# Order of expert matmuls, combines and row products in the steady-state expert loop of the tensor and vector engines

A Trainium2 kernel in raw Bass, reviewed for correctness before it was run.

## The reference

~~~python
import jax
import jax.numpy as jnp
from jax import lax
import numpy as np
D_MODEL = 1024
BATCH = 1
SEQ = 512
DEPTH = 1
RET_HEADS = 4
RET_DK = 256
RET_DV = 512
RET_QK = RET_HEADS * RET_DK
RET_V = RET_HEADS * RET_DV
RET_CHUNK = 128
ROPE_BASE = 10000.0
LRU_WIDTH = 1536
LRU_BLOCKS = 8
LRU_BLOCK = LRU_WIDTH // LRU_BLOCKS
CONV_WIDTH = 4
LRU_C = 8.0
N_GROUPS = 4
EXPERTS_PER_GROUP = 8
N_EXPERTS = N_GROUPS * EXPERTS_PER_GROUP
TOP_K = 2
D_EXPERT = 512
MOE_ROWS = 128
IN_WIDTHS = (RET_QK, RET_QK, RET_V, RET_V, LRU_WIDTH, LRU_WIDTH, 2 * D_MODEL)
LN_EPS = 1e-5
DEEPNORM_ALPHA = (2.0 * DEPTH) ** 0.25
DEEPNORM_BETA = (8.0 * DEPTH) ** -0.25
kernel_name = 'hybrid_retention_rglru_hmoe_deepnorm'
def _layer_norm(x, g, b):
    xf = x.astype(jnp.float32)
    mu = xf.mean(-1, keepdims=True)
    var = jnp.square(xf - mu).mean(-1, keepdims=True)
    return ((xf - mu) * lax.rsqrt(var + LN_EPS) * g + b).astype(x.dtype)
def _head_norm(t):
    mu = t.mean(-1, keepdims=True)
    var = jnp.square(t - mu).mean(-1, keepdims=True)
    return (t - mu) * lax.rsqrt(var + LN_EPS)
def _rotary(t):
    S = t.shape[1]
    half = t.shape[-1] // 2
    inv = ROPE_BASE ** (-jnp.arange(half, dtype=jnp.float32) / half)
    ang = jnp.arange(S, dtype=jnp.float32)[:, None] * inv[None, :]
    cos = jnp.cos(ang)[None, :, None, :]
    sin = jnp.sin(ang)[None, :, None, :]
    t1, t2 = t[..., :half], t[..., half:]
    return jnp.concatenate([t1 * cos - t2 * sin, t1 * sin + t2 * cos], axis=-1)
def _retention(q, k, v):
    B, S, H, DK = q.shape
    DV = v.shape[-1]
    C = RET_CHUNK
    NC = S // C
    log_g = jnp.log1p(-(2.0 ** (-5.0 - jnp.arange(H, dtype=jnp.float32))))
    pos = jnp.arange(C, dtype=jnp.float32)
    diff = pos[:, None] - pos[None, :]
    causal = diff >= 0
    d_mask = jnp.where(causal[None], jnp.exp(log_g[:, None, None] * jnp.where(causal, diff, 0.0)[None]), 0.0)
    xi = jnp.exp(log_g[:, None] * (pos + 1.0)[None])
    zeta = jnp.exp(log_g[:, None] * (C - 1.0 - pos)[None])
    chunk_decay = jnp.exp(log_g * C)
    k = k * (DK ** -0.5)
    def to_chunks(t):
        return t.reshape(B, NC, C, H, t.shape[-1]).transpose(1, 0, 3, 2, 4)
    qc, kc, vc = to_chunks(q), to_chunks(k), to_chunks(v)
    def step(state, inp):
        qi, ki, vi = inp
        scores = jnp.einsum('bhnd,bhmd->bhnm', qi, ki) * d_mask
        inner = jnp.einsum('bhnm,bhme->bhne', scores, vi)
        cross = jnp.einsum('bhnd,bhde->bhne', qi, state) * xi[None, :, :, None]
        new_state = state * chunk_decay[None, :, None, None] + jnp.einsum(
            'bhmd,bhme->bhde', ki * zeta[None, :, :, None], vi)
        return new_state, inner + cross
    state0 = jnp.zeros((B, H, DK, DV), jnp.float32)
    _, out = lax.scan(step, state0, (qc, kc, vc))
    return out.transpose(1, 0, 3, 2, 4).reshape(B, S, H, DV)
def _causal_conv(u, w, b):
    out = lax.conv_general_dilated(
        u, w[:, None, :].astype(u.dtype), window_strides=(1,), padding=[(CONV_WIDTH - 1, 0)],
        dimension_numbers=('NWC', 'WIO', 'NWC'), feature_group_count=u.shape[-1])
    return out + b
def _rg_lru(u, w_r, b_r, w_i, b_i, lam):
    B, S, W = u.shape
    ub = u.reshape(B, S, LRU_BLOCKS, LRU_BLOCK)
    r = jax.nn.sigmoid(jnp.einsum('bsnc,ncd->bsnd', ub, w_r).reshape(B, S, W) + b_r)
    i = jax.nn.sigmoid(jnp.einsum('bsnc,ncd->bsnd', ub, w_i).reshape(B, S, W) + b_i)
    log_a = -LRU_C * r * jax.nn.softplus(-lam.astype(jnp.float32))
    a = jnp.exp(log_a)
    inp = jnp.sqrt(-jnp.expm1(2.0 * log_a)) * (i * u)
    def combine(left, right):
        a1, b1 = left
        a2, b2 = right
        return a1 * a2, a2 * b1 + b2
    _, h = lax.associative_scan(combine, (a, inp), axis=1)
    return h
def _hier_moe(x, w_group, b_group, w_exp_router, b_exp_router, w_e_gate, w_e_up, w_e_down):
    B, S, D = x.shape
    N = B * S
    xt = x.reshape(N, D)
    rows = jnp.arange(N)
    g_logits = (xt @ w_group + b_group).astype(jnp.float32)
    g_prob = jax.nn.softmax(g_logits, axis=-1)
    g_idx = jnp.argmax(g_logits, axis=-1)
    g_w = g_prob[rows, g_idx]
    e_logits = (xt @ w_exp_router + b_exp_router).astype(jnp.float32)
    e_logits = e_logits.reshape(N, N_GROUPS, EXPERTS_PER_GROUP)[rows, g_idx]
    top_v, top_i = lax.top_k(e_logits, TOP_K)
    weights = g_w[:, None] * jax.nn.softmax(top_v, axis=-1)
    expert = g_idx[:, None] * EXPERTS_PER_GROUP + top_i
    M = N * TOP_K
    flat_e = expert.reshape(M)
    flat_w = weights.reshape(M)
    flat_tok = jnp.repeat(rows, TOP_K)
    order = jnp.argsort(flat_e)
    se = flat_e[order]
    counts = jnp.zeros((N_EXPERTS,), jnp.int32).at[flat_e].add(1)
    padded = (counts + MOE_ROWS - 1) // MOE_ROWS * MOE_ROWS
    starts = jnp.cumsum(counts) - counts
    pad_ends = jnp.cumsum(padded)
    pad_starts = pad_ends - padded
    dest = pad_starts[se] + jnp.arange(M) - starts[se]
    n_groups_rows = -(-(M + N_EXPERTS * (MOE_ROWS - 1)) // MOE_ROWS)
    m_pad = n_groups_rows * MOE_ROWS
    row_tok = jnp.full((m_pad,), N, jnp.int32).at[dest].set(flat_tok[order])
    row_w = jnp.zeros((m_pad,), jnp.float32).at[dest].set(flat_w[order])
    group_e = jnp.minimum(
        jnp.searchsorted(pad_ends, jnp.arange(n_groups_rows) * MOE_ROWS, side='right'), N_EXPERTS - 1)
    x_rows = jnp.concatenate([xt, jnp.zeros((1, D), xt.dtype)], axis=0)[row_tok]
    x_rows = x_rows.reshape(n_groups_rows, MOE_ROWS, D)
    def expert_rows(args):
        xb, e = args
        h = jax.nn.silu(xb @ w_e_gate[e]) * (xb @ w_e_up[e])
        return h @ w_e_down[e]
    y_rows = lax.map(expert_rows, (x_rows, group_e)).reshape(m_pad, D)
    y = jax.ops.segment_sum(y_rows * row_w[:, None].astype(y_rows.dtype), row_tok, num_segments=N + 1)[:N]
    return y.reshape(B, S, D)
def _layer(x, w_in, b_merge, conv_w, conv_b, w_rg_r, b_rg_r, w_rg_i, b_rg_i, lru_lambda,
           w_ret_o, w_lru_o, w_out, ln1_g, ln1_b, w_group, b_group, w_exp_router, b_exp_router,
           w_e_gate, w_e_up, w_e_down, ln2_g, ln2_b):
    B, S, D = x.shape
    f32 = jnp.float32
    splits = [int(s) for s in np.cumsum(IN_WIDTHS)[:-1]]
    q, k, v, g, u_lru, gate_lru, gate_logits = jnp.split(x @ w_in, splits, axis=-1)
    q = _rotary(q.astype(f32).reshape(B, S, RET_HEADS, RET_DK))
    k = _rotary(k.astype(f32).reshape(B, S, RET_HEADS, RET_DK))
    v = v.astype(f32).reshape(B, S, RET_HEADS, RET_DV)
    ret = _head_norm(_retention(q, k, v)).reshape(B, S, RET_V)
    ret = (jax.nn.silu(g.astype(f32)) * ret).astype(x.dtype)
    u = _causal_conv(u_lru, conv_w, conv_b)
    h = _rg_lru(u.astype(f32), w_rg_r, b_rg_r, w_rg_i, b_rg_i, lru_lambda)
    lru = (jax.nn.gelu(gate_lru.astype(f32)) * h).astype(x.dtype)
    gates = jax.nn.sigmoid((gate_logits + b_merge).astype(f32)).astype(x.dtype)
    gate_ret, gate_rec = jnp.split(gates, 2, axis=-1)
    merged = gate_ret * (ret @ w_ret_o) + gate_rec * (lru @ w_lru_o)
    x = _layer_norm(DEEPNORM_ALPHA * x + merged @ w_out, ln1_g, ln1_b)
    moe = _hier_moe(x, w_group, b_group, w_exp_router, b_exp_router, w_e_gate, w_e_up, w_e_down)
    return _layer_norm(DEEPNORM_ALPHA * x + moe, ln2_g, ln2_b)
def setup_inputs(seed: int = 0) -> dict:
    key = jax.random.key(seed)
    ks = jax.random.split(key, 32)
    f32 = jnp.float32
    D = D_MODEL
    L = DEPTH
    sd = D ** -0.5
    beta = DEEPNORM_BETA
    def nrm(k, shape, scale):
        return jax.random.normal(k, shape, f32) * scale
    x = nrm(ks[0], (BATCH, SEQ, D), 1.0)
    w_in = jnp.concatenate([
        nrm(ks[1], (L, D, RET_QK), sd),
        nrm(ks[2], (L, D, RET_QK), sd),
        nrm(ks[3], (L, D, RET_V), sd * beta),
        nrm(ks[4], (L, D, RET_V), sd),
        nrm(ks[5], (L, D, LRU_WIDTH), sd),
        nrm(ks[6], (L, D, LRU_WIDTH), sd),
        nrm(ks[7], (L, D, 2 * D), sd)], axis=-1)
    b_merge = nrm(ks[8], (L, 2 * D), 0.01)
    conv_w = nrm(ks[9], (L, CONV_WIDTH, LRU_WIDTH), CONV_WIDTH ** -0.5)
    conv_b = nrm(ks[10], (L, LRU_WIDTH), 0.01)
    w_rg_r = nrm(ks[11], (L, LRU_BLOCKS, LRU_BLOCK, LRU_BLOCK), LRU_BLOCK ** -0.5)
    b_rg_r = nrm(ks[12], (L, LRU_WIDTH), 0.01)
    w_rg_i = nrm(ks[13], (L, LRU_BLOCKS, LRU_BLOCK, LRU_BLOCK), LRU_BLOCK ** -0.5)
    b_rg_i = nrm(ks[14], (L, LRU_WIDTH), 0.01)
    a_c = jax.random.uniform(ks[15], (L, LRU_WIDTH), f32, 0.9, 0.999)
    a0 = a_c ** (1.0 / LRU_C)
    lru_lambda = jnp.log(a0) - jnp.log1p(-a0)
    w_ret_o = nrm(ks[16], (L, RET_V, D), beta * RET_V ** -0.5)
    w_lru_o = nrm(ks[17], (L, LRU_WIDTH, D), beta * LRU_WIDTH ** -0.5)
    w_out = nrm(ks[18], (L, D, D), beta * sd)
    ln1_g = 1.0 + nrm(ks[19], (L, D), 0.01)
    ln1_b = nrm(ks[20], (L, D), 0.01)
    w_group = nrm(ks[21], (L, D, N_GROUPS), sd)
    b_group = nrm(ks[22], (L, N_GROUPS), 0.01)
    w_exp_router = nrm(ks[23], (L, D, N_EXPERTS), sd)
    b_exp_router = nrm(ks[24], (L, N_EXPERTS), 0.01)
    w_e_gate = nrm(ks[25], (L, N_EXPERTS, D, D_EXPERT), sd)
    w_e_up = nrm(ks[26], (L, N_EXPERTS, D, D_EXPERT), beta * sd)
    w_e_down = nrm(ks[27], (L, N_EXPERTS, D_EXPERT, D), beta * D_EXPERT ** -0.5)
    ln2_g = 1.0 + nrm(ks[28], (L, D), 0.01)
    ln2_b = nrm(ks[29], (L, D), 0.01)
    return {'x': x, 'w_in': w_in, 'b_merge': b_merge, 'conv_w': conv_w, 'conv_b': conv_b,
            'w_rg_r': w_rg_r, 'b_rg_r': b_rg_r, 'w_rg_i': w_rg_i, 'b_rg_i': b_rg_i,
            'lru_lambda': lru_lambda, 'w_ret_o': w_ret_o, 'w_lru_o': w_lru_o, 'w_out': w_out,
            'ln1_g': ln1_g, 'ln1_b': ln1_b, 'w_group': w_group, 'b_group': b_group,
            'w_exp_router': w_exp_router, 'b_exp_router': b_exp_router, 'w_e_gate': w_e_gate,
            'w_e_up': w_e_up, 'w_e_down': w_e_down, 'ln2_g': ln2_g, 'ln2_b': ln2_b}
def reference(x, w_in, b_merge, conv_w, conv_b, w_rg_r, b_rg_r, w_rg_i, b_rg_i, lru_lambda,
              w_ret_o, w_lru_o, w_out, ln1_g, ln1_b, w_group, b_group, w_exp_router, b_exp_router,
              w_e_gate, w_e_up, w_e_down, ln2_g, ln2_b):
    for l in range(DEPTH):
        x = _layer(x, w_in[l], b_merge[l], conv_w[l], conv_b[l], w_rg_r[l], b_rg_r[l], w_rg_i[l],
                   b_rg_i[l], lru_lambda[l], w_ret_o[l], w_lru_o[l], w_out[l], ln1_g[l], ln1_b[l],
                   w_group[l], b_group[l], w_exp_router[l], b_exp_router[l], w_e_gate[l], w_e_up[l],
                   w_e_down[l], ln2_g[l], ln2_b[l])
    return x
_drawn_inputs = setup_inputs
def setup_inputs(seed=0):
    import zlib
    import numpy as np
    out = dict(_drawn_inputs(seed))
    spreads = {}
    factors = {'b_merge': 8.0,
     'conv_b': 8.0,
     'w_rg_r': 3.251,
     'b_rg_r': 58.734,
     'b_rg_i': 29.144,
     'ln1_g': 4.825,
     'ln1_b': 5.105,
     'b_group': 8.0,
     'b_exp_router': 8.0,
     'ln2_g': 30.074,
     'ln2_b': 32.138}
    for name, (base, spread) in spreads.items():
        noise = np.random.default_rng([zlib.crc32(name.encode()), seed]).standard_normal(out[name].shape)
        drawn = base * np.exp(spread * noise) if base else spread * noise
        out[name] = jnp.asarray(drawn.astype(out[name].dtype))
    for name, factor in factors.items():
        out[name] = (out[name] * factor).astype(out[name].dtype)
    return out
~~~

## The kernel before

This version passed the check below.

Parts that the change does not touch are left out, as marked.

~~~python
from contextlib import ExitStack
import numpy as np
import concourse.bass as bass
from concourse import mybir
F32 = mybir.dt.float32
F32R = mybir.dt.float32r
BF16 = mybir.dt.bfloat16
I32, U32 = mybir.dt.int32, mybir.dt.uint32
ALU = mybir.AluOpType
ACT = mybir.ActivationFunctionType
AX = mybir.AxisListType.X
ds = bass.ds
P = 128
TOKENS, D = 512, 1024
TT = TOKENS // P
KD = D // P
HEADS, DK, DV = 4, 256, 512
WIDTH, BLOCK = 1536, 192
WT = WIDTH // P
GROUPS, PER_GROUP, EXPERTS, FE = 4, 8, 32, 512
OFF_Q, OFF_K, OFF_V = 0, HEADS * DK, 2 * HEADS * DK
OFF_G = OFF_V + HEADS * DV
OFF_U = OFF_G + HEADS * DV
OFF_GATE = OFF_U + WIDTH
OFF_MERGE = OFF_GATE + WIDTH
EPS = 1e-5
ALPHA = 2.0 ** 0.25
ROWS = 64
BLOCKS = TOKENS // ROWS
MAX_OVERFLOW = (2 * TOKENS) // ROWS - 1
LIST_COLS = BLOCKS * EXPERTS
OVER = (BLOCKS - 1) * EXPERTS
NO_ROW = 4096
NEAR = 4
# ... lines 35 to 38 left out
V_CONV_W, V_CONV_B, V_BR, V_BI, V_LAM, V_MERGE, V_ROWS = 0, 48, 60, 72, 84, 96, 112
RING = 4
U_LRU = 0
U_GREC = U_LRU + 24
U_LO = U_GREC + 8
U_QK0 = U_LO + 16
U_HEAD = U_QK0 + 4
U_LAST = U_HEAD + 48
U_GRET = U_LAST + 8
U_RET3 = U_GRET + 8
U_OUT = U_RET3 + 4
U_END = U_OUT + 8
MRING = 21
M_END = 6 * EXPERTS
LAST = EXPERTS - 1
# ... lines 54 to 81 left out
def layer(nc, io, out):
    ctx = ExitStack()
    with ctx:
        BASE = 16896
        ctx.enter_context(nc.sbuf_tensor("fence", [P, 53000], F32))
        def at(name, kb, shape, dt=F32):
            return nc.alloc_sbuf_tensor_at(name, shape, dt, offset=BASE + int(kb * 1024))
        def sem(name):
            return ctx.enter_context(nc.semaphore(name))
        bank = ctx.enter_context(nc.psum_tensor("bank", [P, 8, 512], F32))
# ... lines 92 to 132 left out
        xg = at("xg", 136, [P, D])
        ht, ht_last = at("ht", 201, [P, FE // P, ROWS]), at("ht_last", 202, [P, FE // P, ROWS])
        iota_t = at("iota_t", 142, [P, TOKENS])
        pick_last = at("pick_last", 130, [P, TOKENS], F32R)
# ... lines 137 to 190 left out
        x2_dram = nc.dram_tensor("x2_dram", [TOKENS, D], F32).ap()
        list_dram = nc.dram_tensor("list_dram", [ROWS * LIST_COLS, 1], I32).ap()
        list_w_dram = nc.dram_tensor("list_w_dram", [ROWS * LIST_COLS, 1], I32).ap()
# ... lines 194 to 460 left out
        def _(act):
# ... lines 462 to 707 left out
            act.wait_ge(ovf_ready, 1)
            ht_out(0, ht)
            act.wait_ge(first_ready, 1)
            for e in range(LAST - 1):
                gate_rows(gu_unit(e + 1), e + 1)
                xe_out(e + 2)
                y_high(down_unit(e), 1, y_hi, first_w[:, e:e + 1])
                ht_out(e + 1, ht)
            def rows_high(t):
                finished(gu_unit(LAST - 1))
# ... lines 718 to 729 left out
            with act.If(n_over > 0):
                with act.Fori(0, MAX_OVERFLOW) as j:
                    with act.If(n_over > j):
                        xe_out(j + EXPERTS)
                        gate_rows(6 * j + M_END, j + EXPERTS)
                        ht_out(j + EXPERTS, ht)
                        act.wait_ge(cur_w_ok, 2 * j + 2)
                        y_high(6 * j + (M_END + 4), 1, y_hi, cur_w[:, 0:1])
# ... lines 738 to 751 left out
        def _(dve):
# ... lines 753 to 1125 left out
            step.wait()
            best_group(early)
            biased(e_log, early, GROUPS, 36)
            step.wait()
            is_best(early)
            step.wait()
            marked_ids(early)
            step.wait()
            first_of_best(early)
            step.wait()
            other_groups(early)
            step.wait()
            mask(early)
            group_exponents(early)
            step.wait()
            best_two(early)
            step.wait()
            best_ids(early)
            step.wait()
            chosen(early)
            dve.wait_ge(routed, TT)
            biased(g_log, late, 0, GROUPS)
            step.wait()
            members(early)
            best_group(late)
            biased(e_log, late, GROUPS, 36)
            step.wait()
            is_best(late)
            step.wait()
            marked_ids(late)
            dve.wait_ge(members_ok, 1)
            dve.wait_ge(ranked, 1)
            places(early)
            step.wait()
            select(early)
            first_of_best(late)
            step.wait()
            other_groups(late)
            step.wait()
            mask(late)
            step.wait()
            best_two(late)
            group_exponents(late)
            step.wait()
            best_ids(late)
            b3 = best8[:, :].rearrange("p (t n) -> p n t", n=8)
            tt(diff, b3[:, 1, :], b3[:, 0, :], ALU.subtract).then_inc(exp_ok, 1)
            step.wait()
            chosen(late)
            step.wait()
            members(late)
            def per_pick(ap, n):
                return ap.unsqueeze(2).to_broadcast([P, 2 * TT, n])
            tt(ids[:, :, 0:EXPERTS], mem[:, :, :], per_pick(val_f[:, :], 32), ALU.mult).then_inc(ids_ok, 1)
            dve.wait_ge(exp_ok, 2)
            step(dve.tensor_reduce(red[:, :], exps_t, AX, ALU.add))
            step.wait()
            step(dve.scalar_tensor_tensor(red[:, :], diff, 1.0, red[:, :], ALU.add, ALU.mult))
            step.wait()
            step(dve.reciprocal(wts[:, 0:TT], red[:, :]))
            step.wait()
            step(tt(wts[:, TT:2 * TT], wts[:, 0:TT], diff, ALU.mult))
            step.wait()
            tt(ids[:, :, EXPERTS:2 * EXPERTS], mem[:, :, :], per_pick(wts[:, :], 32), ALU.mult).then_inc(ids_w_ok, 1)
            dve.wait_ge(ranked, 2)
            dve.wait_ge(members_ok, 2)
            places(late)
            step.wait()
            select(late)
            af = addr_f[:, :]
            exp_row = over_c[:, 0:32]
            for k in range(2):
                step(tt(prod[:, TT * k:TT * k + TT, :], mem[:, TT * k:TT * k + TT, :],
                        ranks, ALU.mult))
            step.wait()
            step(dve.tensor_reduce(af[:, 0:8], prod[:, :, :], AX, ALU.add))
            step.wait()
            tt(hot_r[:, :, :], iota_r[:, :].unsqueeze(1).to_broadcast([P, 2 * TT, ROWS]), per_pick(af[:, 0:8], ROWS), ALU.is_equal).then_inc(hot_r_ok, 1)
            dve.wait_ge(first_built, 1)
            dve.tensor_scalar(first_x[0:ROWS, :], bank[0:ROWS, 3, 0:EXPERTS], float(NO_ROW), None, ALU.add).then_inc(first_idx, 1)
            step(dve.tensor_scalar(first_t[:, :], bank[:, 3, 0:EXPERTS], float(NO_ROW), None, ALU.add))
            dve.tensor_copy(first_w[:, :], bank[:, 3, EXPERTS:2 * EXPERTS]).then_inc(first_ready, 1)
            step(tt(prod[:, :, :], mem[:, :, :], exp_row.unsqueeze(1).to_broadcast([P, 2 * TT, 32]), ALU.mult))
            step.wait()
            step(dve.tensor_reduce(af[:, 8:16], prod[:, :, :], AX, ALU.add))
            step.wait()
            rows_log, cols_log, exp_log = (n.bit_length() - 1 for n in (ROWS, LIST_COLS, EXPERTS))
            si, in_blk, blk = slot_i[:, 0:8], slot_i[:, 8:16], slot_i[:, 16:24]
            step(dve.tensor_copy(si, af[:, 0:8]))
            step.wait()
            step(dve.tensor_scalar(in_blk, si, ROWS - 1, cols_log, ALU.bitwise_and, ALU.logical_shift_left))
            step(dve.tensor_scalar(blk, si, rows_log, exp_log, ALU.logical_shift_right, ALU.logical_shift_left))
            step.wait()
            step(tt(si, in_blk, blk, ALU.add))
            step.wait()
            dve.scalar_tensor_tensor(addr[:, :], af[:, 8:16], -float(EXPERTS), si, ALU.add, ALU.add).then_inc(addr_ok, 1)
            total = bank[:, 7, 128:160]
            for b in range(BLOCKS - 1):
                step(dve.tensor_scalar(over[:, 32 * b:32 * b + 32], total, float(ROWS * (b + 1)), None, ALU.is_gt))
            step.wait()
            step(dve.memset(over_s[:, :], 0.0))
            step.wait()
            step(dve.tensor_tensor_scan(over_r[:, :], over[:, :], over_s[:, :], 0.0, ALU.add, ALU.add))
            step.wait()
            step(dve.tensor_copy(ovf_row[:, 32:33], over_r[:, OVER - 1:OVER]))
            step(tt(over_s[:, :], over_r[:, :], over[:, :], ALU.subtract))
            step.wait()
            step(dve.scalar_tensor_tensor(over_s[:, :], over_s[:, :], part[:, :], over[:, :], ALU.is_equal, ALU.mult))
            step.wait()
            step(tt(over_s[:, :], over_s[:, :], over_c[:, :], ALU.mult))
            step.wait()
            dve.tensor_reduce(ovf_col[:, :], over_s[:, :], AX, ALU.add).then_inc(ovf_ok, 1)
            def build_pick(dst, t_col):
                dve.tensor_scalar(dst[:, :], iota_t[:, :], t_col, None, ALU.is_equal).then_inc(pick_ok, 1)
            def gate_up_rows(s):
                dve.wait_ge(m_silu, s + 1)
                rows = h_rows[0:ROWS, :].rearrange("q (h b p) -> q h b p", b=2, p=P)
                tt(rows, bank[ROWS:P, 0, :].rearrange("q (h p b) -> q h b p", b=2, p=P), rows, ALU.mult).then_inc(h_ok, 1)
            gate_up_rows(0)
            dve.wait_ge(ovf_turned, 1)
            step(dve.tensor_copy(ovf_row[0:1, 0:16], bank[0:1, 7, 256:272]))
            step.wait()
            dve.tensor_scalar(ovf_row[0:1, 16:32], ovf_row[0:1, 0:16], EXPERTS - 1, None, ALU.bitwise_and).then_inc(ovf_ready, 1)
            def y_low(s, b, dst, high, w):
                dve.wait_ge(yhi_ok, s + 1)
                dve.scalar_tensor_tensor(stored_rows(dst[:, :]), by_rows(bank[:, b, :]), w, stored_rows(high[:, :].bitcast(F32)),
                                         ALU.mult, ALU.subtract).then_inc(ylo_ok, 1)
            def add_z(a, first=False, tiles=range(TT)):
                for t in tiles:
                    dve.wait_ge(z_made, a + (t + 1))
                    if not first:
                        dve.wait_ge(z_added, a + (t - 3))
                    z = x2[:, t, :].rearrange("p (b n) -> p b n", b=2)
                    tt(z, z, bank[:, 2:4, :] if t % 2 == 0 else bank[:, 6:8, :], ALU.add).then_inc(z_added, 1)
            dve.wait_ge(x2a_ok, TT)
            def rows_low(t):
                dve.wait_ge(x2_hi_ok, t + 1)
                dve.wait_ge(z_added, 4 * (LAST - 2) + t + 1)
                sub(x2_lo[:, t, :], x2[:, t, :], x2_hi[:, t, :]).then_inc(x2_split, 1)
            for e in range(LAST):
                if e:
                    add_z(4 * (e - 1), e == 1, (0, 1))
                if e == LAST - 1:
                    dve.wait_ge(m_done, gu_unit(LAST - 1) + 2)
                    step(dve.tensor_copy(ident_r[:, :], ident[:, :]))
                    step.wait()
                    rows_low(0)
                    rows_low(1)
                gate_up_rows(e + 1)
                if e:
                    add_z(4 * (e - 1), e == 1, (2, 3))
                build_pick(pick, first_t[:, e:e + 1])
                if e == LAST - 1:
                    rows_low(2)
                y_low(e, 1, y_lo, y_hi, first_w[:, e:e + 1])
            dve.wait_ge(h_turned, LAST + 1)
            build_pick(pick_last, first_t[:, LAST:LAST + 1])
            rows_low(3)
            y_low(LAST, 4, y_lo_last, y_hi_last, first_w[:, LAST:LAST + 1])
            dve.memset(mv[:, 0:1], EPS).then_inc(eps_set, 1)
            n_over = dve.value_load(ovf_row[0:1, 32:33], min_val=0, max_val=MAX_OVERFLOW)
            with dve.If(n_over > 0):
                dve.wait_ge(lists_in, 64)
                for t in range(TT):
                    dve.wait_ge(z_made, 4 * (LAST - 1) + t + 1)
                    dve.tensor_copy(x2[:, t, :].rearrange("p (b n) -> p b n", b=2), z_end[t]).then_inc(z_added, 1)
                with dve.Fori(0, MAX_OVERFLOW) as j:
                    with dve.If(n_over > j):
                        col = dve.value_load(ovf_row[0:1, ds(j, 1)], min_val=0, max_val=LIST_COLS - 1)
                        dve.tensor_copy(cur_t[:, :], lists[:, ds(col, 1)]).then_inc(cur_w_ok, 1)
                        dve.tensor_copy(cur_w[:, :], lists_w[:, ds(col, 1)].bitcast(F32)).then_inc(cur_w_ok, 1)
                        dve.wait_ge(cur_w_ok, 2 * j + 2)
                        build_pick(pick, cur_t[:, 0:1])
                        gate_up_rows(j + EXPERTS)
                        y_low(j + EXPERTS, 1, y_lo, y_hi, cur_w[:, 0:1])
                        add_z(4 * j + 4 * LAST)
                dve.wait_ge(z_redone, TT)
            dve.wait_ge(ln2_in, 32)
            for t in range(TT):
                mean, std, std_inv = stats[:, 12 * t + 1:12 * t + 2], stats[:, 12 * t + 3:12 * t + 4], stats[:, 12 * t + 4:12 * t + 5]
                halves = [slice(512 * c_, 512 * c_ + 512) for c_ in range(2)]
                dve.wait_ge(f_mean, t + 1)
                for c_, cols in enumerate(halves):
                    step(dve.scalar_tensor_tensor(x2[:, t, cols].rearrange("q (p b) -> q p b", b=NEAR), z_end[t][:, c_, :].rearrange("q (b p) -> q p b", b=NEAR),
                                                  mean, ln2[:, 0, cols].rearrange("q (p b) -> q p b", b=NEAR), ALU.add, ALU.mult))
                dve.wait_ge(f_std, t + 2)
                step(dve.reciprocal(std_inv, std))
                step.wait()
                for cols in halves:
                    dve.scalar_tensor_tensor(x2[:, t, cols], x2[:, t, cols], std_inv, ln2[:, 1, cols], ALU.mult, ALU.add).then_inc(f_ok, 1)
        @block.tensor
        def _(pe):
            def products(dst, pairs, first=True, last=True):
                n = len(pairs)
                for x, (sh, sl, mh, ml) in enumerate(pairs):
                    pe.matmul(dst, sh, mh, start=first and x == 0, stop=False)
                    pe.matmul(dst, sh, ml, start=False, stop=False)
                    ins = pe.matmul(dst, sl, mh, start=False, stop=last and x == n - 1)
                return ins
            def ready(u):
                pe.wait_ge(split_done, u.n + 1 + RING)
            def cols_unit(u, b):
                ready(u)
                for k in range(KD):
                    last = products(bank[:, b, :], [(w_hi[:, u.slot, P * k:P * k + P], w_lo[:, u.slot, P * k:P * k + P],
                                                     xt_hi[:, k, :], xt_lo[:, k, :])], k == 0, k == KD - 1)
                last.then_inc(units_done, 1)
            pe.sem_inc(units_done, RING)
            pe.sem_inc(rg_done, 6)
            pe.sem_inc(scored, 4)
            pe.sem_inc(pv_ok, 4)
            pe.sem_inc(turned, 4)
            pe.sem_inc(gates_ok, 6)
            pe.sem_inc(gelu_ok, 3)
            pe.sem_inc(normed_ok, 4)
            pe.wait_ge(ident_ok, 2)
            def warm(n):
                for _ in range(n):
                    pe.matmul(bank[:, 6, P * (TT - 1):P * TT], ident[:, :], ident[:, :], start=True, stop=True)
            def turn_x_rows(tiles, counted):
                for k in range(KD):
                    for t in tiles:
                        if k == 0:
                            pe.wait_ge(x_in[t], 16)
                        if t == TT - 2 and k == KD - 1:
                            pe.wait_ge(vec_ready, 1)
                        last = pe.transpose(bank[:, k, P * t:P * t + P], x_rows[:, t, P * k:P * k + P], ident[:, :])
                    if counted:
                        last.then_inc(xt_turned, 1)
            def first_unit(side, ks):
                u, cols = Unit(U_LRU), slice(256 * side, 256 * side + 256)
                for k in ks:
                    pe.wait_ge(xt_split, KD * side + k + 1)
                    last = products(bank[:, 0, cols], [(w_hi[:, u.slot, P * k:P * k + P], w_lo[:, u.slot, P * k:P * k + P],
                                                        xt_hi[:, k, cols], xt_lo[:, k, cols])], k == 0, k == KD - 1)
                return last
            warm(12)
            turn_x_rows((0,), False)
            warm(1)
            turn_x_rows((1,), True)
            ready(Unit(U_LRU))
            first_unit(0, range(KD))
            pe.wait_ge(vec_in, 96)
            pe.transpose(bank[:, 7, P * (TT - 1):P * (TT - 1) + V_ROWS], vec_rows[0:V_ROWS, :], ident[0:V_ROWS, 0:V_ROWS]).then_inc(vec_turned, 1)
            turn_x_rows((2, 3), True)
            first_unit(1, range(KD)).then_inc(units_done, 1)
            def rg_tiles(s):
                def corner(part, g, block):
                    at = 256 * g if block == 0 else 256 * (1 - g)
                    return part[:, at:at + P]
                def both_gates(part):
                    return part[:, P:2 * P]
                def whole(b, w_of, t):
                    hi, lo = w_of(rg_hi), w_of(rg_lo)
                    pe.matmul(bank[:, b, :], hi, conv_hi[:, t, :], start=True, stop=False)
                    pe.matmul(bank[:, b, :], hi, conv_lo[:, t, :], start=False, stop=False)
                    pe.matmul(bank[:, b, :], lo, conv_hi[:, t, :], start=False, stop=False)
                def half_rows(banks, w_of):
                    for x, (w, c_) in enumerate(((rg_hi, conv_hi), (rg_hi, conv_lo), (rg_lo, conv_hi))):
                        for block, b in enumerate(banks):
                            side = slice(64 * block, 64 * block + 64)
                            last = pe.matmul(bank[:, b, :], w_of(w, side, block), c_[side, 1, :], start=False, stop=x == 2)
                    last.then_inc(rg_done, 2)
                pe.wait_ge(rg_split, s + 2)
                pe.wait_ge(u_out, 3 * s + 1)
                pe.wait_ge(conv_split, 3 * s + 1)
                for g, b in ((0, 0), (1, 6)):
                    whole(b, lambda w, g=g: corner(w[:, 0, :], g, 0), 0)
                pe.wait_ge(u_out, 3 * s + 2)
                whole(1, lambda w: both_gates(w[:, 0, :]), 0)
                pe.wait_ge(u_out, 3 * s + 3)
                pe.wait_ge(gelu_ok, 3 * s + 1 + 3)
                pe.wait_ge(conv_split, 3 * s + 3)
                for g, b in ((0, 2), (1, 3)):
                    whole(b, lambda w, g=g: corner(w[:, 1, :], g, 1), 2)
                whole(7, lambda w: both_gates(w[:, 1, :]), 2)
                for g, banks in ((0, (0, 2)), (1, (6, 3))):
                    half_rows(banks, lambda w, side, block, g=g: corner(w[side, 2, :], g, block))
                half_rows((1, 7), lambda w, side, block: both_gates(w[side, 2, :]))
            for i in range(2):
                for half in range(2):
                    s = 2 * i + half
                    for j in range(3):
                        if s or j:
                            pe.wait_ge(gates_ok, 6 * s + (1, 4, 5)[j])
                            cols_unit(Unit(U_LRU, 6 * half + j, i, 12), j)
                    for j in range(3):
                        pe.wait_ge(gelu_ok, 3 * s + j + 1)
                        if j == 0:
# ... lines 1415 to 1534 left out
                if ks[-1] == KD - 1:
                    last.then_inc(proj_ok, 1)
            pe.wait_ge(gret_ok, KD)
            for t in (0, 1):
                project(0, t, range(6))
            for t in (0, 1):
                project(0, t, range(6, KD))
            for t in (2, 3):
                project(0, t, range(KD))
            pe.wait_ge(ret_out, 8 * HEADS + 8)
            for t in range(TT):
                pe.wait_ge(z_ok, t + 1)
                project(1, t, range(KD))
                if t == 2:
                    router(0)
                if t:
                    turn_x2(t - 1)
            def keep_warm(n):
                for _ in range(n):
                    pe.matmul(bank[:, 0, 0:P], ident[:, :], ident[:, :], start=True, stop=True)
            router(1)
            router(2)
            turn_x2(3)
            router(3)
            def rank(tiles):
                for t in tiles:
                    dst = bank[:, 7, 32 * t:32 * t + 32]
                    for k in range(min(t + 1, TT)):
                        last = pe.matmul(dst, tri_bf[:, :] if k == t else ones_bf[:, :], mem_bf[:, 32 * k:32 * k + 32],
                                         start=k == 0, stop=k == min(t, TT - 1))
                last.then_inc(ranked, 1)
            def pick_rows(t):
                for h in range(2):
                    last = pe.matmul(bank[ROWS * h:ROWS * h + ROWS, 4, :], sel[:, t, :], x2[:, t, 512 * h:512 * h + 512],
                                     start=t == 0, stop=t == TT - 1)
                return last
            keep_warm(3)
            pe.wait_ge(members_ok, 1)
            rank(range(TT - 1))
            keep_warm(3)
            pe.wait_ge(sel_ok, 1)
            for t in range(TT - 2):
                pick_rows(t)
            pe.wait_ge(members_ok, 2)
            rank((TT - 1, TT))
            pick_rows(TT - 2)
            pe.wait_ge(sel_ok, 2)
            pick_rows(TT - 1).then_inc(picked, 1)
            def lists_part(js):
                for j in js:
                    for side in (0, ROWS):
                        last = pe.matmul(bank[side:side + ROWS, 3, 0:2 * EXPERTS], hot_r[:, j, :], ids[:, j, :], start=j == 0, stop=j == 2 * TT - 1)
                return last
            pe.wait_ge(z_ok, 2 * TT)
            pe.wait_ge(ids_ok, 1)
            pe.wait_ge(hot_r_ok, 1)
            pe.wait_ge(ids_w_ok, 1)
            lists_part(range(3))
            for k in range(NEAR):
                pe.wait_ge(rows_ok, 1 + k // 2)
                last = pe.transpose(bank[:, 5, P * k:P * k + P], rows_0[:, P * k:P * k + P], ident[:, :])
            last.then_inc(xe_turned, 1)
            lists_part(range(3, 2 * TT)).then_inc(first_built, 1)
            def turn_x(s):
                pe.wait_ge(xg_in, 16 * s)
                pe.wait_ge(xe_ok, s)
                pe.sem_inc(pe_marks, 1)
                for k in range(KD):
                    last = pe.transpose(bank_x[:, k, :], xg[0:ROWS, P * k:P * k + P], ident[0:ROWS, 0:ROWS])
                last.then_inc(xe_turned, 1)
            def loaded_m(n):
                pe.wait_ge(m_loaded[n % MRING], 16 * (n // MRING + 1))
            def gate_up_half(half, gate, up):
                for k in range(4):
                    for side, w in ((0, gate), (ROWS, up)):
                        last = pe.matmul(bank[side:side + ROWS, 0, :], xe[:, 4 * half + k, :], w[:, FE * k:FE * k + FE],
                                         start=half == 0 and k == 0, stop=half == 1 and k == 3)
                        if k == 3:
                            last.then_inc(m_done, 1)
            def gate_up(e, half):
                if half == 0:
                    pe.wait_ge(xe_ok, e + 1)
                    if e:
                        pe.wait_ge(h_ok, e)
                elif isinstance(e, int) and e == 0:
                    pe.wait_ge(xe_rest, 1)
                n = gu_unit(e) + 2 * half
                loaded_m(n)
                loaded_m(n + 1)
                gate_up_half(half, m_raw[n % MRING], m_raw[(n + 1) % MRING])
            def turn_h(s):
                pe.wait_ge(h_ok, s + 1)
                if not (isinstance(s, int) and s == 0):
                    pe.wait_ge(ht_ok, s)
                pe.sem_inc(pe_marks, 1)
                for k in range(FE // P):
                    last = pe.transpose(bank_t[:, k, :], h_rows[0:ROWS, P * k:P * k + P], ident[0:ROWS, 0:ROWS])
                last.then_inc(h_turned, 1)
            def down_half(half, h, b, w):
                for k in range(2):
                    for c_ in range(2):
                        last = pe.matmul(bank[ROWS * c_:ROWS * c_ + ROWS, b, :], h[:, 2 * half + k, :],
                                         w[:, D * k + 512 * c_:D * k + 512 * c_ + 512],
                                         start=half == 0 and k == 0, stop=half == 1 and k == 1)
                last.then_inc(m_done, 1)
            def down(e, h, b, halves=range(2)):
                pe.wait_ge(ht_ok, e + 1)
                if e and b == 1:
                    pe.wait_ge(ylo_ok, e)
                for half in halves:
                    n = down_unit(e) + half
                    loaded_m(n)
                    down_half(half, h, b, m_raw[n % MRING])
            def combine(a, tiles, sources, first=False):
                for t in tiles:
                    if not (first and t < 2):
                        pe.wait_ge(z_added, a + (t - 1))
                    for x, (choose, high, low) in enumerate(sources):
                        for y in (high, low):
                            for b in range(2):
                                side = ROWS * b
                                last = pe.matmul(bank[:, (2 if t % 2 == 0 else 6) + b, :], choose[side:side + ROWS, P * t:P * t + P],
                                                 y[side:side + ROWS, :], start=x == 0 and y is high,
                                                 stop=x == len(sources) - 1 and y is low)
                    last.then_inc(z_made, 1)
            def combine_next(e, tiles):
                pe.wait_ge(ylo_ok, e + 1)
                pe.wait_ge(pick_ok, e + 1)
                combine(4 * e, tiles, [(pick, y_hi, y_lo)], e == 0)
            for half in range(2):
                gate_up(0, half)
            turn_x(1)
            pe.wait_ge(ovf_ok, 1)
            pe.transpose(bank[0:1, 7, 256:256 + P], ovf_col[:, :], ident[:, :]).then_inc(ovf_turned, 1)
            turn_h(0)
            for e in range(LAST):
                gate_up(e + 1, 0)
                if e == 1:
                    pe.wait_ge(ovf_ready, 1)
                    pe.wait_ge(first_ready, 1)
                if e:
                    combine_next(e - 1, (0, 1))
                gate_up(e + 1, 1)
                if e:
                    combine_next(e - 1, (2, 3))
                if e + 2 < EXPERTS:
                    turn_x(e + 2)
                down(e, ht, 1, (0,))
                if e == LAST - 1:
                    turn_h(e + 1)
                down(e, ht, 1, (1,))
                if e < LAST - 1:
                    turn_h(e + 1)
            down(LAST, ht_last, 4)
            def rows_so_far(t):
                pe.wait_ge(x2_split, t + 1)
                for y in (x2_hi, x2_lo):
                    for b in range(2):
                        last = pe.matmul(z_end[t][:, b, :], ident_r[:, :], y[:, t, 512 * b:512 * b + 512], start=y is x2_hi, stop=False)
                return last
            def finish_rows(t, last_expert, choose, high, low):
                for y in (high, low):
                    for b in range(2):
                        side = ROWS * b
                        last = pe.matmul(z_end[t][:, b, :], choose[side:side + ROWS, P * t:P * t + P], y[side:side + ROWS, :],
                                         start=False, stop=last_expert and y is low)
                return last
            pe.wait_ge(z_added, 4 * (LAST - 1))
            pe.wait_ge(ylo_ok, LAST)
            pe.wait_ge(pick_ok, LAST + 1)
            for t in range(TT):
                if t == 2:
                    pe.wait_ge(h_ok, LAST + 1)
                if t == 3:
                    pe.wait_ge(ht_ok, LAST + 1)
                rows_so_far(t)
                finish_rows(t, False, pick, y_hi, y_lo)
                if t == 0:
                    pe.wait_ge(ylo_ok, LAST + 1)
                finish_rows(t, True, pick_last, y_hi_last, y_lo_last).then_inc(z_made, 1)
            pe.wait_ge(ovf_ready, 1)
            n_over = pe.value_load(ovf_row[0:1, 32:33], min_val=0, max_val=MAX_OVERFLOW)
            with pe.If(n_over > 0):
                pe.wait_ge(z_added, 4 * LAST)
                with pe.Fori(0, MAX_OVERFLOW) as j:
                    with pe.If(n_over > j):
                        s = j + EXPERTS
                        turn_x(s)
                        pe.wait_ge(xe_ok, s + 1)
                        pe.wait_ge(h_ok, s)
                        pe.wait_ge(ovf_in, 96 * j + 96)
                        for half in range(2):
                            gate_up_half(half, m_raw[2 * half], m_raw[2 * half + 1])
                        turn_h(s)
                        pe.wait_ge(ht_ok, s + 1)
                        pe.wait_ge(ylo_ok, s)
                        for half in range(2):
                            down_half(half, ht, 1, m_raw[4 + half])
                        pe.wait_ge(ylo_ok, s + 1)
                        pe.wait_ge(pick_ok, s + 1)
                        combine(4 * j + 4 * LAST, range(TT), [(pick, y_hi, y_lo)])
                        pe.wait_ge(z_added, 4 * j + (4 * LAST + 4))
                for t in range(TT):
                    for b in range(2):
                        last = pe.matmul(z_end[t][:, b, :], ident[:, :], x2[:, t, 512 * b:512 * b + 512], start=True, stop=True)
                    last.then_inc(z_redone, 1)
_INS = ['x', 'w_in', 'b_merge', 'conv_w', 'conv_b', 'w_rg_r', 'b_rg_r', 'w_rg_i', 'b_rg_i', 'lru_lambda', 'w_ret_o',
        'w_lru_o', 'w_out', 'ln1_g', 'ln1_b', 'w_group', 'b_group', 'w_exp_router', 'b_exp_router', 'w_e_gate',
        'w_e_up', 'w_e_down', 'ln2_g', 'ln2_b']
def _tables():
    half = DK // 2
    inv = np.float32(10000.0) ** (-np.arange(half, dtype=np.float32) / np.float32(half))
    ang = np.arange(TOKENS, dtype=np.float32)[None, :] * inv[:, None]
    rope = np.stack([np.cos(ang), np.sin(ang)]).astype(np.float32)
    log_g = np.log1p(-(2.0 ** (-5.0 - np.arange(HEADS))))
    diff = np.arange(TOKENS)[None, :] - np.arange(P)[:, None]
    decay = np.where(diff >= 0, np.exp(log_g[:, None, None] * np.maximum(diff, 0)), 0.0) * DK ** -0.5
    return rope, decay.astype(np.float32)
def kernel(**inputs):
    import concourse.bacc as _bacc
    from concourse.bass_utils import run_bass_kernel_spmd as _run
    nc = _bacc.Bacc("TRN2", target_bir_lowering=False, num_devices=1)
    arrays, io = {}, {}
    rope, decay = _tables()
    given = {n: inputs[n] for n in _INS}
    given.update(rope=rope, decay=decay)
    for name, value in given.items():
        a = np.ascontiguousarray(value)
        arrays[f"in_{name}_dram"] = a
        io[name] = nc.dram_tensor(f"in_{name}_dram", a.shape, mybir.dt.from_np(a.dtype), kind="ExternalInput").ap()
    out = nc.dram_tensor("out_0_dram", (1, TOKENS, D), F32, kind="ExternalOutput").ap()
    layer(nc, io, out)
    r = _run(nc, [arrays], core_ids=[0])
    return r.results[0]["out_0_dram"]
~~~

## The change

The change shortens the path from one expert's gate/up products to the next stage. The tensor engine now runs both halves of `gate_up(e + 1, ...)` back to back, turns the next expert's rows, and fits the combine of expert `e - 1` around the halves of `down(e, ...)`. The vector engine takes `gate_up_rows(e + 1)` first in each trip, so `h_rows` is ready for `turn_h` sooner, and adds the combined tiles afterwards. Arithmetic, buffers and semaphores stay the same.

~~~diff
--- before.py
+++ after.py
@@ -1262,17 +1262,17 @@
                 dve.wait_ge(x2_hi_ok, t + 1)
                 dve.wait_ge(z_added, 4 * (LAST - 2) + t + 1)
                 sub(x2_lo[:, t, :], x2[:, t, :], x2_hi[:, t, :]).then_inc(x2_split, 1)
             for e in range(LAST):
+                gate_up_rows(e + 1)
                 if e:
                     add_z(4 * (e - 1), e == 1, (0, 1))
                 if e == LAST - 1:
                     dve.wait_ge(m_done, gu_unit(LAST - 1) + 2)
                     step(dve.tensor_copy(ident_r[:, :], ident[:, :]))
                     step.wait()
                     rows_low(0)
                     rows_low(1)
-                gate_up_rows(e + 1)
                 if e:
                     add_z(4 * (e - 1), e == 1, (2, 3))
                 build_pick(pick, first_t[:, e:e + 1])
                 if e == LAST - 1:
@@ -1671,16 +1671,16 @@
                 gate_up(e + 1, 0)
                 if e == 1:
                     pe.wait_ge(ovf_ready, 1)
                     pe.wait_ge(first_ready, 1)
+                gate_up(e + 1, 1)
+                if e + 2 < EXPERTS:
+                    turn_x(e + 2)
                 if e:
                     combine_next(e - 1, (0, 1))
-                gate_up(e + 1, 1)
+                down(e, ht, 1, (0,))
                 if e:
                     combine_next(e - 1, (2, 3))
-                if e + 2 < EXPERTS:
-                    turn_x(e + 2)
-                down(e, ht, 1, (0,))
                 if e == LAST - 1:
                     turn_h(e + 1)
                 down(e, ht, 1, (1,))
                 if e < LAST - 1:
~~~

## The check

The check is the build for the chip, then a run in the instruction-level simulator with its race detector on. The run must end, and the outputs must be finite and agree with the reference within bounds. The ways it can end:

A. it passes
B. a data race: two accesses to the same memory (SBUF, PSUM or DRAM) that nothing orders, a PSUM bank conflict among them
C. a semaphore race: a wait that different increments can meet, or an increment or clear that is not ordered with a wait and can change what the wait sees
D. deadlock or hang: instructions wait on each other for ever, whether the build finds the cycle, the simulator stops, or the run times out
E. NaN or inf turns up in an output or on the way
F. wrong values: finite, but they differ from the reference by more than the check allows
G. a read of memory that was never written or still holds another tile's data, or an access out of bounds
H. the build refuses the kernel: no space, an operand or instruction that the hardware rules do not allow, or a check of the builder such as low-precision accumulation
I. the chip stops the program with an error

## The review, before the run

The changed parts are the `for e in range(LAST)` loops of PE and DVE. ACT is unchanged, so its order must still fit both.

**m_done and the weight ring.** Per trip PE still issues `gate_up(e+1,0)`, `gate_up(e+1,1)`, `down(e,0)`, `down(e,1)`. Increments stay 2+2+1+1 in the same order, so ring reuse and `finished(...)` thresholds hold.

**pe_marks.** `turn_x(e+2)` still precedes `turn_h(e+1)`. Safe.

**y_hi reuse.** ACT overwrites `y_hi` in `y_high(down_unit(e), ...)`, which needs the complete bank 1, so both down halves. `combine_next(e - 1, (2, 3))` now sits between those halves but still precedes `down(e, ht, 1, (1,))`. The Trainium skill's "TensorE: Matmul & The Clock Gate" states that matmuls finish in program order, so the final down increment covers the combine's reads.

**pick and y_lo reuse.** `build_pick(pick, ...)` and `y_low(e, ...)` still follow `add_z(..., (2, 3))`, whose last wait on `z_made` is `z_made >= 4*(e-1)+4`. Safe.

**Banks 2, 3, 6, 7.** Tile `t` waits `z_added >= a + (t - 1)`, meaning the previous user of its bank pair has been read. Tiles 2 and 3 need tiles 0 and 1 added, which DVE does before it waits on 2 and 3. The waits on `ovf_ready` and `first_ready` still precede the first combine.

**Banks 0 and 1.** `gate_up(e+1,0)` waits `h_ok >= e+1`; `down(e)` waits `ylo_ok >= e`. A combine inside the bank 1 accumulation uses other banks, so its `start=True` cannot clear bank 1's bits.

**Ordinary trips, e = 1 to 29.** DVE waits `m_silu >= e+2`. ACT's `gate_rows(gu_unit(e + 1), e + 1)` needs `gate_up(e+1)`, which PE now issues before any combine. Then `turn_x`, the combine, `add_z`, down and `turn_h` follow. No cycle.

**Last trip, e = 30.** This deserves the least trust. ACT's loop ends at `range(LAST - 1)`, and an unshown tail handles expert 31 together with `rows_high(t)`.

`rows_high(t)` must read the finished `x2[:, t, :]`. That requires `z_added >= 4*29 + t + 1`, so 117 for tile 0 and 118 for tile 1. DVE's `rows_low` carries the same count.

The old DVE order was `add_z((0, 1))`, `rows_low(0)`, `rows_low(1)`, then `gate_up_rows(LAST)`. It fits an ACT tail of `rows_high(0)`, `rows_high(1)`, then `gate_rows(gu_unit(LAST), LAST)`. The old PE order combined tiles 0 and 1 before `gate_up(31, 1)`, leaving ACT idle there. With `gate_rows` first on ACT, the old `rows_low` calls would have delayed `gate_up_rows(31)` for nothing.

Under that tail the new order closes a ring:
- DVE stands in `gate_up_rows(31)` at `dve.wait_ge(m_silu, s + 1)`, needing 32.
- The 32nd `m_silu` comes from ACT's `gate_rows` for expert 31, queued behind `rows_high(0)`.
- `rows_high(0)` waits for `z_added` 117, while DVE has reached only 116.
- The 117th increment is in `add_z(4 * (e - 1), e == 1, (0, 1))`, now after `gate_up_rows(31)` on DVE.

PE can finish `gate_up(31)`, combine tiles 0 and 1 and run `down(30,0)`. It then stops at tile 2, which also needs `z_added` 117. Nobody can move.

If the hidden tail calls `gate_rows` before `rows_high(0)`, the ring is absent and the new order works. The diff touches no ACT line, and the old DVE order argues for `rows_high` first.

**Numerics and layout.** The same operations run on the same operands and `x2` is summed in the same order. No new shape, dtype or uninitialised read appears.

Chances: A 0.33, B 0.04, C 0.02, D 0.57, E 0.01, F 0.01, G 0.01, H 0.005, I 0.005.

Forecast: D

## The result

The version deadlocked.

~~~text
DeadlockException: Deadlock detected!
simulate(): machine quiescent with 23 timeline(s) still parked — deadlock:
  core 0 I-10035: parked on DeviceAcquire { device: Engine { engine: PE, component: WAIT_STAGE }, role: OTHER, parts: DeviceParts { mask: 65535, mode: 0 } }
  core 0 I-10035: parked on SemWait { wait: SyncWait { sync_type: semaphore, id: 240, ant_name: Some("z_added"), wait_mode: sem_ge_imm, wait_value: Some(117), wait_reg: None }, receive_overhead_ns: 29 }
  core 0 I-10036: parked on DeviceAcquire { device: Engine { engine: PE, component: WAIT_STAGE }, role: OTHER, parts: DeviceParts { mask: 65535, mode: 0 } }
  core 0 I-10037: parked on DeviceAcquire { device: Engine { engine: PE, component: WAIT_STAGE }, role: OTHER, parts: DeviceParts { mask: 65535, mode: 0 } }
  core 0 I-10038: parked on DeviceAcquire { device: Engine { engine: PE, component: WAIT_STAGE }, role: OTHER, parts: DeviceParts { mask: 65535, mode: 0 } }
  core 0 I-10040: parked on DeviceAcquire { device: Engine { engine: PE, component: WAIT_STAGE }, role: OTHER, parts: DeviceParts { mask: 65535, mode: 0 } }
  core 0 I-10041: parked on DeviceAcquire { device: Engine { engine: PE, component: WAIT_STAGE }, role: OTHER, parts: DeviceParts { mask: 65535, mode: 0 } }
  core 0 I-10042: parked on DeviceAcquire { device: Engine { engine: PE, component: WAIT_STAGE }, role: OTHER, parts: DeviceParts { mask: 65535, mode: 0 } }
  core 0 I-10043: parked on DeviceAcquire { device: Engine { engine: PE, component: WAIT_STAGE }, role: OTHER, parts: DeviceParts { mask: 65535, mode: 0 } }
  core 0 I-10268: parked on SemWait { wait: SyncWait { sync_type: semaphore, id: 96, ant_name: Some("barrier_Pool_Activation_PE_DVE_SP_gather"), wait_mode: sem_ge_imm, wait_value: Some(4), wait_reg: None }, receive_overhead_ns: 8 }
  core 0 I-1158: parked on SemWait { wait: SyncWait { sync_type: semaphore, id: 250, ant_name: Some("f_ok"), wait_mode: sem_ge_imm, wait_value: Some(2), wait_reg: None }, receive_overhead_ns: 0 }
  core 0 I-2625: parked on SemWait { wait: SyncWait { sync_type: semaphore, id: 240, ant_name: Some("z_added"), wait_mode: sem_ge_imm, wait_value: Some(117), wait_reg: None }, receive_overhead_ns: 8 }
  core 0 I-2627: parked on DeviceAcquire { device: Engine { engine: Activation, component: WAIT_STAGE }, role: OTHER, parts: DeviceParts { mask: 65535, mode: 0 } }
  core 0 I-4578: parked on SemWait { wait: SyncWait { sync_type: semaphore, id: 232, ant_name: Some("m_silu"), wait_mode: sem_ge_imm, wait_value: Some(32), wait_reg: None }, receive_overhead_ns: 7 }
[cut]
~~~

## The repair

A later version passed the same check. Against the failing version:

~~~diff
--- before.py
+++ after.py
@@ -1257,27 +1257,29 @@
                         dve.wait_ge(z_added, a + (t - 3))
                     z = x2[:, t, :].rearrange("p (b n) -> p b n", b=2)
                     tt(z, z, bank[:, 2:4, :] if t % 2 == 0 else bank[:, 6:8, :], ALU.add).then_inc(z_added, 1)
             dve.wait_ge(x2a_ok, TT)
             def rows_low(t):
                 dve.wait_ge(x2_hi_ok, t + 1)
                 dve.wait_ge(z_added, 4 * (LAST - 2) + t + 1)
                 sub(x2_lo[:, t, :], x2[:, t, :], x2_hi[:, t, :]).then_inc(x2_split, 1)
             for e in range(LAST):
-                gate_up_rows(e + 1)
+                if e < LAST - 1:
+                    gate_up_rows(e + 1)
                 if e:
                     add_z(4 * (e - 1), e == 1, (0, 1))
                 if e == LAST - 1:
                     dve.wait_ge(m_done, gu_unit(LAST - 1) + 2)
                     step(dve.tensor_copy(ident_r[:, :], ident[:, :]))
                     step.wait()
                     rows_low(0)
                     rows_low(1)
+                    gate_up_rows(e + 1)
                 if e:
                     add_z(4 * (e - 1), e == 1, (2, 3))
                 build_pick(pick, first_t[:, e:e + 1])
                 if e == LAST - 1:
                     rows_low(2)
                 y_low(e, 1, y_lo, y_hi, first_w[:, e:e + 1])
             dve.wait_ge(h_turned, LAST + 1)
             build_pick(pick_last, first_t[:, LAST:LAST + 1])
             rows_low(3)
~~~

## Which parts matter

Each of these was run through the same check:

- only the part of the repair at lines 1266 to 1266 (from `gate_up_rows(e + 1)`) of the failing version: deadlocked, as before
- only the part of the repair at lines 1275 to 1275 (from `if e:`) of the failing version: deadlocked, as before

## Why

With `LAST = 31`, everything happens in trip `e = 30` of the expert loop.

**Count on entry.** `add_z` runs in trips 1 to 30, four increments each. DVE therefore enters trip 30 with `z_added` at 29 × 4 = 116. Number 117 comes only from `add_z(4 * (e - 1), e == 1, (0, 1))` in trip 30.

**Code order in the failing version.**
- DVE, trip 30: `gate_up_rows(31)` first, whose first line is `dve.wait_ge(m_silu, s + 1)`, here 32. `add_z(116, ..., (0, 1))` comes after it.
- ACT: its loop `for e in range(LAST - 1)` calls `gate_rows` for experts 1 to 30. Expert 31 is left to the tail, most of which is not printed. By the message, a wait for `z_added` 117 stands in that tail ahead of the 32nd `m_silu`.
- PE, trip 30: `gate_up(31, 1)`, then tiles 0 and 1 of `combine(116, ...)`, which wait for 115 and 116, then `down(30, ..., (0,))`. Tile 2 follows and waits for 116 + 2 − 1 = 117.

**The ring.** DVE waits for ACT's 32nd `m_silu`. ACT waits for `z_added` 117, which DVE would give in the next statement. PE waits for the same 117 and is a victim: `z_made` for tiles 0 and 1 needs nothing that is missing.

**Match with the message.** It lists `m_silu` with `wait_value: Some(32)` and `z_added` with `Some(117)` twice. I-10035 is beside PE wait-stage entries and fits tile 2. I-2625 is next to I-2627, which waits for the Activation wait stage, so it is taken as ACT. I-4578 fits `gate_up_rows(31)` on DVE. The `f_ok` and barrier waits fit work further downstream.

In the old order `add_z((0, 1))` preceded `gate_up_rows(31)`, so 117 and 118 came before DVE asked for `m_silu` 32.

**The repair** moves one call. `if e < LAST - 1:` takes `gate_up_rows(31)` away from the head of trip 30, and the line after `rows_low(1)` puts it back behind `add_z` and the two `rows_low` calls. DVE then raises `z_added` to 118 and ACT can go on to the 32nd `m_silu`. This breaks the ring; it does not merely quiet the checker.

Neither half is enough:
- Only line 1275: the early call stays, so DVE stops in the same place. The later call is never reached.
- Only line 1266: `gate_up_rows(31)` vanishes. `h_ok` cannot reach 32, and `turn_h(31)` on PE waits for 32. This is a different deadlock by the code, a wait with no producer that can still be reached; its message is not printed.

The PE reordering and the early `gate_up_rows` in trips 0 to 29 are not at fault: the repair keeps both and passes.

**Not settled.** Most of the ACT tail is not printed (lines 718 to 729 are left out). That the parked wait is in `rows_high(0)` is inferred from the number, since `4 * (LAST - 2) + t + 1` is 117 for `t = 0`, and from the name. That `gate_rows` raises `m_silu` is likewise inferred. Placing `gate_up_rows(31)` directly after `add_z((0, 1))`, ahead of the `ident_r` copy, might also do (not run).

## On a chip

The chip would hang too, because the ring is in the program's own semaphore waits. The Trainium skill's "Debugging Trainium Hangs" names an unsatisfiable set of semaphore waits as a cause of hangs, and its "TensorE: Matmul & The Clock Gate" gives ScalarE and VectorE strict FIFO queues and lets PE pull only weight loads ahead. No chip run is shown.

## The review in hindsight

The review forecast D and described the ring that occurred, with the same numbers: `m_silu` 32, `z_added` 117 against 116 reached, and PE stopped at tile 2.

The deciding step was leaving the ordinary trips and examining the last one apart, because "ACT's loop ends at `range(LAST - 1)`" while the DVE and PE loops run over `range(LAST)`. A check of trips 1 to 29 alone finds no cycle, and the repair, which keeps the new order there, bears that out.

The deciding lines of the ACT tail were not printed, so its order had to be inferred. The review did so from the old DVE order, in which `rows_low(0)` and `rows_low(1)` stood before `gate_up_rows(LAST)`, and it said what would overturn the inference: "If the hidden tail calls `gate_rows` before `rows_high(0)`, the ring is absent". The result agrees with the tail it judged more likely. It also kept PE out of the ring and showed it only as one more waiter on 117, which the repair confirms by leaving the PE order alone.

## What to carry to other kernels

When a wait is moved ahead of work on one engine, list the increments that now stand behind it and find who needs them before that wait can be met. Do this for the first and last trips separately, above all where engines have different loop bounds or a peeled tail: here trips 0 to 29 could keep the new order and only trip 30 closed the ring. When the cure moves a call, check both the removal and the new place; here each half alone deadlocked.
